# Gated recurrence, short convolution and a sixteen-expert routed feed-forward layer

A Trainium2 kernel in raw Bass, and a series of changes to it. Each change is traced through the code, then its result is given.

Five engine streams run side by side and are ordered by explicit semaphores. Weight chunks land in `raw` buffers, three in the first half and six in the second; the scalar engine writes a rounded high part with `hi`, the vector engine the remainder with `lo`, and the tensor engine multiplies the parts into PSUM banks. In the first half, tile n of a projection goes through `bank[n % 2]` and is read out by the scalar or the vector engine in `evacuate`, while the recurrence levels are interleaved with the chunks. In the second half, tokens are scattered into expert blocks of 128 rows in `xg_dram`, 16 expert blocks and up to 8 overflow blocks are processed in loops, and the results are stored to `yg_dram` and gathered back. The counts awaited in the loops are computed from the block index by helpers such as `count_of` and `store_count`.

## The inputs

The reference program's inputs, by name, type and shape:

~~~text
x_prompt: float32 [1, 512, 1024]
x_sample: float32 [8, 4, 1024]
state_hgrn: float32 [1, 8, 4, 128, 128]
state_conv: float32 [1, 8, 2, 512]
w_in: float32 [1, 1024, 3584]
w_out: float32 [1, 1024, 1024]
lower_bounds: float32 [1, 512]
hgrn_norm_g: float32 [1, 512]
conv_w: float32 [1, 3, 512]
conv_norm_g: float32 [1, 512]
ln1_g: float32 [1, 1024]
ln1_b: float32 [1, 1024]
ln2_g: float32 [1, 1024]
ln2_b: float32 [1, 1024]
w_router: float32 [1024, 16]
router_bias: float32 [16]
w_gate: float32 [1, 16, 1024, 512]
w_up: float32 [1, 16, 1024, 512]
w_down: float32 [1, 16, 512, 1024]
~~~

## The kernel

This version passes the check below. Parts that the changes do not touch are left out, as marked.

~~~python
from contextlib import ExitStack
import numpy as np
import concourse.bass as bass
from concourse import mybir
F32 = mybir.dt.float32
F32R = mybir.dt.float32r
U8 = mybir.dt.uint8
I32 = mybir.dt.int32
U32 = mybir.dt.uint32
ALU = mybir.AluOpType
ACT = mybir.ActivationFunctionType
AX = mybir.AxisListType.X
P = 128
D = 1024
KT = D // P
SEQ, DB, DS = 512, 8, 4
NS = DB * DS
T = SEQ + NS
NTT = (T + P - 1) // P
H = 4
NC = SEQ // P
LEVELS = 7
SLEVELS = 2
CW = 256
N_IN = 3584
NCH = N_IN // CW
NWO = D // CW
UW = 2 + SEQ + DB * (2 + DS)
E, TOPG, FF = 16, 4, 512
NOV = 8
NBLK = E + NOV
ALPHA = float(2 ** 0.25)
LN_EPS, RMS_EPS = 1e-5, 1e-6
ORDER = [("f", 2), ("f", 3), ("q", 0), ("q", 1), ("v", 4), ("v", 5), ("gc", 10), ("gc", 11),
         ("cx", 12), ("cx", 13), ("gb", 8), ("gb", 9), ("g", 6), ("g", 7)]
def out_tiles():
    out = []
    for o, (kind, _) in enumerate(ORDER):
        out += [(kind, o, j) for j in range(NTT if kind == "v" else CW // P)]
    return out
TILES = out_tiles()
BY_DVE = ("cx", "gb")
FIRST_LEVEL_STEP = 6
C_ID, C_TRI, C_BLK, C_ONE, C_RST, C_SM = 0, 128, 256, 384, 512, 512 + T
C_N = C_SM + 80
SM_E16, SM_E128, SM_G4, SM_VAL, SM_SEQ, SM_IOTA = 0, 16, 32, 36, 41, 49
def constants():
    p = np.arange(P)
    c = np.zeros((P, C_N), np.float32)
    c[:, C_ID:C_ID + P] = np.eye(P)
    c[:, C_TRI:C_TRI + P] = p[:, None] < p[None, :]
    c[:, C_BLK:C_BLK + P] = (p[:, None] // 64) == (p[None, :] // 64)
    c[:, C_ONE:C_ONE + P] = 1.0
    t = np.arange(T)
    c[:, C_RST:C_RST + T] = np.where(t < SEQ, t % P != 0, (t - SEQ) % DS != 0)
    s = c[:, C_SM:]
    s[:, SM_E16:SM_E16 + E] = E - np.arange(E)
    s[:, SM_E128:SM_E128 + E] = P * np.arange(E)
    s[:, SM_G4:SM_G4 + TOPG] = TOPG - np.arange(TOPG)
    s[:, SM_VAL:SM_VAL + NTT] = (np.arange(NTT)[None, :] * P + p[:, None]) < T
    s[:, SM_SEQ:SM_SEQ + DB] = (p[:, None] // DS) == np.arange(DB)[None, :]
    s[:, SM_IOTA:SM_IOTA + NOV] = np.arange(NOV)
    m = np.zeros((P, LEVELS, P), np.float32)
    for l in range(LEVELS):
        L = 1 << l
        m[:, l, :] = ((p[:, None] // (2 * L) == p[None, :] // (2 * L)) & (p[:, None] % (2 * L) < L)
                      & (p[None, :] % (2 * L) >= L))
    return c, m.reshape(P, LEVELS * P)
def build(nc, a):
    ctx = ExitStack()
    def sem(name):
        return ctx.enter_context(nc.semaphore(name))
    with ctx:
        xg_dram = nc.dram_tensor("x_by_slot", (NBLK * P, D), F32, kind="Internal").ap()
        yg_dram = nc.dram_tensor("y_by_slot", (NBLK * P, D), F32, kind="Internal").ap()
        FW = 35472
        FA = ctx.enter_context(nc.sbuf_tensor("FA", [P, FW], F32))
        RA = ctx.enter_context(nc.sbuf_tensor("RA", [P, 68 * 256], F32R))
        masks = ctx.enter_context(nc.sbuf_tensor("masks", [P, LEVELS * P], U8))
        itab = ctx.enter_context(nc.sbuf_tensor("itab", [P, 16], I32))
        slot_i = ctx.enter_context(nc.sbuf_tensor("slot_i", [P, 2 * NTT], I32))
        bank = [ctx.enter_context(nc.psum_tensor(f"bank{i}", [P, 512], F32)) for i in range(8)]
        def fa(off, n):
            return FA[:, off:off + n]
# ... lines 85 to 94 left out
        K = 256
# ... lines 96 to 106 left out
        yc = heads(Z0)
        E0 = Z0 + H * T
        ex = [heads(E0), heads(E0 + H * T)]
        AT0 = E0 + 2 * H * T
        att = fa(AT0, H * NC * P).rearrange("p (h c t) -> p h c t", h=H, c=NC)
        att_s = fa(AT0 + H * NC * P, H * NS).rearrange("p (h t) -> p h t", h=H)
# ... lines 113 to 118 left out
        assert SQ0 + 72 + 512 <= FW, (SQ0 + 584, FW)
        k_tok = fa(E0 + H * T, H * NC * P).rearrange("p (h c k) -> p h c k", h=H, c=NC)
        state = fa(E0, NC * H * P).rearrange("p (c h v) -> p c h v", c=NC, h=H)
        k_tok_s = fa(Q0 + H * T, 512).rearrange("p (h k) -> p h k", h=H)
        v_msk = fa(Q0 + H * T + 512, DB * P).rearrange("p (b v) -> p b v", b=DB)
# ... lines 124 to 178 left out
        def wait_evacuated(eng, n):
            if n in act_tiles:
                eng.wait_ge(s_eva, act_tiles.index(n) + 1)
            else:
                eng.wait_ge(s_evd, dve_tiles.index(n) + 1)
        def tiles_of(o):
            return [n for n, t in enumerate(TILES) if t[1] == o]
        def halves(view, L, n):
            w = view[:, :, 0:n].rearrange("p h (n s l) -> p h n s l", s=2, l=L)
            return w[:, :, :, 0, :], w[:, :, :, 1, :], w[:, :, :, 0, L - 1:L]
        def chunk_weights(s, w):
            return split[s][w].rearrange("p (k n) -> p k n", k=KT)
        def tok(tt):
            return slice(tt * P, min((tt + 1) * P, T))
        NP_LEVELS = (LEVELS + 1) * H
        OV_ORDER = (0, 1, 4, 5, 2, 3)
# ... lines 195 to 197 left out
        NE = NTT * E
# ... lines 199 to 206 left out
        def norm_bank(m):
            return bank[[4, 5, 6, 0, 1][m]]
        def raw_use(bi, j):
            return bi if j in (2, 3) else bi + 1
        def gate_count(bi):
            return 2 if isinstance(bi, int) and bi == 0 else 6 * bi + 0
        def up_count(bi):
            return 4 if isinstance(bi, int) and bi == 0 else 6 * bi + 4
        def down_count(bi):
            if isinstance(bi, int) and bi == E - 1:
                return 6 * E
            return 6 * (bi + 1) + 2
        def store_count(bi, par):
            return 8 * (bi - par)
        def count_of(bi, j):
            if isinstance(bi, int) and bi == 0:
                return j + 1 if j < 2 else j - 1
            if isinstance(bi, int) and bi == E:
                return 6 * E - 2 + j - 1
            return 6 * bi + j - 1
        def slot_free_count(bi, j):
            first = isinstance(bi, int) and bi == 0
            if first:
                return count_of(0, 1) if j == 4 else None
            if isinstance(bi, int) and bi == E and j == 3:
                return count_of(E - 1, 3)
            if j >= 3:
                return count_of(bi, j - 3)
            if isinstance(bi, int) and bi == 1 and j == 0:
                return count_of(0, 1)
            return count_of(bi - 1, j + 3)
        @block.sync
        def _(sp):
            sp.dma_start(xn[:, 0:4, :], a["x_prompt"][0].rearrange("(t p) n -> p t n", p=P)).then_inc(s_x, 16)
            sp.dma_start(xn[0:NS, 4, :], a["x_sample"].rearrange("b t n -> (b t) n")).then_inc(s_x, 16)
            sp.dma_start(const, a["const_f32"]).then_inc(s_const, 16)
            pr = sq[:, 0, 0:P]
            sp.dma_start(fa(E0, LEVELS * P), a["const_mask"]).then_inc(s_const, 16)
            sp.dma_start(pr[0:4, :], a["hgrn_norm_g"].rearrange("a (t p) -> (a t) p", p=P)).then_inc(s_par, 16)
            sp.dma_start(pr[4:16, :], a["conv_w"].rearrange("a j (t p) -> (a j t) p", p=P)).then_inc(s_par, 16)
            sp.dma_start(pr[16:20, :], a["conv_norm_g"].rearrange("a (t p) -> (a t) p", p=P)).then_inc(s_par, 16)
            sp.dma_start(pr[20:84, :], a["state_conv"].rearrange("a b j (t p) -> (a b j t) p", p=P)).then_inc(s_par, 16)
            w_in = a["w_in"][0].rearrange("(k p) n -> p k n", p=P)
            w_out = a["w_out"][0].rearrange("(k p) n -> p k n", p=P)
            for c in range(NCH + NWO):
                if c >= 3:
                    sp.wait_ge(s_lo, c - 2)
                src = w_in[:, :, ORDER[c][1] * CW:(ORDER[c][1] + 1) * CW] if c < NCH \
                    else w_out[:, :, (c - NCH) * CW:(c - NCH + 1) * CW]
                sp.dma_start(raw[c % 3].rearrange("p (k n) -> p k n", k=KT), src).then_inc(s_raw[c % 3], 16)
# ... lines 257 to 277 left out
            def gu_src(which, e, c):
                w = w_gu[which][e] if isinstance(e, int) else w_gu[which][bass.ds(e, 1)].squeeze(0)
                return w[c * 512:(c + 1) * 512, :].rearrange("(p t) n -> p (t n)", t=4)
            def d_src(e, c):
                w = a["w_down"][0][e] if isinstance(e, int) else a["w_down"][0][bass.ds(e, 1)].squeeze(0)
                return w[c * 256:(c + 1) * 256, :].rearrange("(p t) n -> p (t n)", t=2)
            def load(slot, src):
                sp.dma_start(raw[slot], src).then_inc(m_raw[slot], 16)
            def moe_loads(bi, e, ep):
                last = isinstance(bi, int) and bi == E
                for j in (2, 3) if last else range(6):
                    sp.wait_ge(m_lo, count_of(bi - 1, j))
                    load(j, gu_src(0, e, j) if j < 2 else d_src(ep, j - 2) if j < 4 else gu_src(1, e, j - 4))
# ... lines 291 to 301 left out
            x_slot = xg_dram.rearrange("(b p) n -> b p n", p=P)
            def load_x(bi, par):
                src = x_slot[bi] if isinstance(bi, int) else x_slot[bass.ds(bi, 1)].squeeze(0)
                sp.dma_start(xg[par], src).then_inc(m_xg[par], 16)
            sp.wait_ge(s_sc, 16 * 2 * NTT)
            load_x(0, 0)
            load_x(1, 1)
            for j in (0, 1, 4, 5):
                sp.wait_ge(m_lo, count_of(0, j))
                load(j, gu_src(j // 4, 1, j % 4))
            sp.wait_ge(m_t, 1)
            load_x(2, 0)
            def load_step(bi, par):
                sp.wait_ge(m_t, bi)
                if not (isinstance(bi, int) and bi == E - 1):
                    load_x(bi + 1, 1 - par)
                moe_loads(bi, bi, bi - 1)
            with sp.Fori(0, (E - 4) // 2) as i:
                load_step(2 * i + 2, 0)
                load_step(2 * i + 3, 1)
            load_step(E - 2, 0)
            load_step(E - 1, 1)
            moe_loads(E, None, E - 1)
            sp.wait_ge(s_slot, 3)
            n_over = sp.value_load(itab[0:1, 0:1], min_val=0, max_val=NOV)
            with sp.Fori(0, NOV // 2) as i:
                for r in range(2):
                    v = 2 * i + r
                    with sp.If(v < n_over):
                        e = sp.value_load(itab[0:1, bass.ds(v + 1, 1)], min_val=0, max_val=E - 1)
                        sp.wait_ge(m_t, E + v)
                        load_x(E + v, r)
                        sp.wait_ge(m_lo, 6 * E + 6 * v)
                        for j in range(2):
                            load(j, gu_src(0, e, j))
                        for j in range(2):
                            load(4 + j, gu_src(1, e, j))
                        for j in range(2):
                            load(2 + j, d_src(e, j))
        @block.gpsimd
        def _(pool):
            nc.gpsimd.memset(fa(U0 + 1024, D), 0.0).then_inc(s_zero, 1)
            pool.wait_ge(s_zero, 1)
            pool.wait_ge(s_xl, 2 * NTT)
            fill_src = fa(U0 + 1024, D).unsqueeze(1).broadcast_to([P, NBLK, D])
            pool.dma_start(xg_dram.rearrange("(b p) n -> p b n", p=P), fill_src).then_inc(s_fill, 16)
            pool.dma_start(yg_dram[E * P:NBLK * P, :].rearrange("(b p) n -> p b n", p=P), fill_src[:, 0:NOV, :]).then_inc(s_fill, 16)
            pool.wait_ge(s_fill, 32)
            pool.wait_ge(s_pt, 1)
            for j in range(4):
                last = nc.gpsimd.memset(u[:, j, 0:2], 0.0)
            last.then_inc(s_upad, 1)
            for n in range(2):
                for tt in range(NTT):
                    rows = NS if tt == NTT - 1 else P
                    if n == 0 and tt == 0:
                        pool.wait_ge(s_slot, 1)
                        pool.wait_ge(s_x1, NTT)
                    pool.indirect_dma_start(
                        out=xg_dram, out_offset=bass.IndirectOffsetOnAxis(ap=slot_i[0:rows, 5 * n + tt:5 * n + tt + 1].bitcast(U32), axis=0),
                        in_=xr[0:rows, tt, :], in_offset=None).then_inc(s_sc, 16)
            y_slot = yg_dram.rearrange("(b p) n -> b p n", p=P)
            def store(bi, par):
                pool.wait_ge(m_ya, bi + 1)
                pool.wait_ge(m_yd, bi + 1)
                dst = y_slot[bi] if isinstance(bi, int) else y_slot[bass.ds(bi, 1)].squeeze(0)
                pool.dma_start(dst, ysb[par]).then_inc(m_st[par], 16)
            with pool.Fori(0, E // 2) as i:
                for par in range(2):
                    store(2 * i + par, par)
            for par in range(2):
                pool.wait_ge(m_st[par], 16 * (E // 2))
            pool.wait_ge(s_slot, 3)
            n_over = pool.value_load(itab[0:1, 0:1], min_val=0, max_val=NOV)
            with pool.Fori(0, NOV // 2) as i:
                for par in range(2):
                    with pool.If(2 * i + par < n_over):
                        store(E + 2 * i + par, par)
                        pool.wait_ge(m_st[par], 16 * (E // 2) + 16 * (i + 1))
            for tt in range(NTT):
                rows = NS if tt == NTT - 1 else P
                for n, dst in enumerate((y_a, y_b)):
                    pool.indirect_dma_start(
                        out=dst[0:rows, tt, :], out_offset=None, in_=yg_dram,
                        in_offset=bass.IndirectOffsetOnAxis(ap=slot_i[0:rows, 5 * n + tt:5 * n + tt + 1].bitcast(U32), axis=0)).then_inc(s_ga, 16)
            for tt in range(NTT):
                pool.wait_ge(s_y1, tt + 1)
                if tt < 4:
                    pool.dma_start(a["out_prompt"][0, tt * P:(tt + 1) * P, :], y_a[:, tt, :]).then_inc(s_out, 16)
                else:
                    pool.dma_start(a["out_sample"].rearrange("b t n -> (b t) n"), y_a[0:NS, tt, :]).then_inc(s_out, 16)
            pool.wait_ge(s_out, 16 * NTT)
            pool.wait_ge(s_cbs, 32)
            pool.wait_ge(s_sto, 16)
            pool.wait_ge(s_stp, 16)
        @block.scalar
        def _(act):
            chain = [0]
            def link(ins):
                chain[0] += 1
                ins.then_inc(s_ac, 1)
                act.wait_ge(s_ac, chain[0])
# ... lines 404 to 410 left out
            nc.scalar.activation(params[:, 0:84], bank[7][:, 0:84], ACT.Copy).then_inc(s_pp, 1)
            def hi(o):
                act.wait_ge(s_raw[o % 3], 16 * (o // 3 + 1))
                if 2 <= o < NCH + 2:
                    act.wait_ge(s_tile, tiles_of(o - 2)[-1] + 1)
                elif o >= NCH + 2:
                    act.wait_ge(s_w, NTT * (o - 1 - NCH))
                nc.scalar.activation(split[o % 2][0], raw[o % 3], ACT.Copy).then_inc(s_hi, 1)
            def evacuate(o):
                for n in tiles_of(o):
                    kind, _, j = TILES[n]
                    if kind in BY_DVE:
                        continue
                    act.wait_ge(s_tile, n + 1)
                    pb, ps = bank[n % 2], bank[2 + n % 2]
                    if kind == "v":
                        rows = P if j < 4 else NS
                        half = ORDER[o][1] - 4
                        nc.scalar.activation(v_tok[0:rows, j, half * CW:(half + 1) * CW], pb[0:rows, 0:CW],
                                             ACT.Copy).then_inc(s_eva, 1)
                        continue
                    h = 2 * (o % 2) + j
                    cols = [(pb[:, :], slice(0, SEQ)), (ps[:, 0:NS], slice(SEQ, T))]
                    if kind == "f":
                        for src, c in cols:
                            nc.scalar.activation(z[:, h, c], src, ACT.Copy)
                        nc.scalar.activation(k[:, h, 0:SEQ], pb[:, :], ACT.Sigmoid, scale=-1.0)
                        nc.scalar.activation(k[:, h, SEQ:T], ps[:, 0:NS], ACT.Sigmoid, scale=-1.0).then_inc(s_eva, 1)
                    elif kind == "gc":
                        if o == 6 and j == 0:
                            act.wait_ge(s_upad, 1)
                        nc.scalar.activation(u[:, h, 2:2 + SEQ], pb[:, :], ACT.Copy)
                        nc.scalar.activation(u[:, h, 2 + SEQ:UW].rearrange("p (b t) -> p b t", b=DB)[:, :, 2:2 + DS],
                                             ps[:, 0:NS].rearrange("p (b t) -> p b t", b=DB), ACT.Copy).then_inc(s_eva, 1)
                    else:
                        dst = q if kind == "q" else sg
                        nc.scalar.activation(dst[:, h, 0:SEQ], pb[:, :], ACT.Silu)
                        nc.scalar.activation(dst[:, h, SEQ:T], ps[:, 0:NS], ACT.Silu).then_inc(s_eva, 1)
            for o in range(NCH + 2):
                if o >= 2:
                    evacuate(o - 2)
                hi(o)
                if o == 5:
                    act.wait_ge(s_abs, 1)
                    link(nc.scalar.activation(ex[0][:, :, :], ex[0][:, :, :], ACT.Exp, scale=-1.0))
                    nc.scalar.activation(ex[0][:, :, :], ex[0][:, :, :], ACT.Ln, bias=1.0).then_inc(s_lnf, 1)
                l = o - FIRST_LEVEL_STEP
                if 0 <= l < LEVELS:
                    act.wait_ge(s_d, l + 1)
                    n = T if l < SLEVELS else SEQ
                    nc.scalar.activation(ex[l % 2][:, :, 0:n], ex[l % 2][:, :, 0:n], ACT.Exp).then_inc(s_e, 1)
            act.wait_ge(s_p, H * LEVELS)
            nc.scalar.activation(ex[1][:, :, :], b[:, :, :], ACT.Exp).then_inc(s_e, 1)
            act.wait_ge(s_d, LEVELS + 1)
            nc.scalar.activation(ex[0][:, :, :], ex[0][:, :, :], ACT.Exp).then_inc(s_e, 1)
            act.wait_ge(s_cbt, 1)
            nc.scalar.activation(cb_out[0:18, :], bank[7][0:18, :], ACT.Copy).then_inc(s_cbo, 1)
            for g in range(2):
# ... lines 469 to 476 left out
                for j in range(4):
                    act.wait_ge(s_cat_f, 8 * g + j + 1)
                    src, row = (yc, 4 + j) if g == 0 else (mix, j)
                    nc.scalar.activation(xT[0][:, row, :], src[:, j, :], ACT.Copy).then_inc(s_cat_h, 1)
            hi(NCH + 2)
            hi(NCH + 3)
            act.wait_ge(s_var, 1)
            nc.scalar.activation(rt[:, 0:NTT], mv1[:, :, 1], ACT.Sqrt, bias=eps_ln).then_inc(s_std, 1)
            act.wait_ge(s_rl, 1)
            nc.scalar.activation(r_p, r_l, ACT.Exp).then_inc(s_re, 1)
            def mhi(bi, j, slot=None):
                act.wait_ge(m_raw[j], 16 * raw_use(bi, j))
                f = slot_free_count(bi, j)
                if f is not None:
                    act.wait_ge(m_use, f)
                nc.scalar.activation(split[j % 3][0], raw[j], ACT.Copy).then_inc(m_hi, 1)
            def x_hi(bi, par):
                for c in range(2):
                    act.wait_ge(m_t, bi + 1)
                    nc.scalar.activation(xgT[par][0][:, 4 * c:4 * c + 4, :], bank[c][:, :].rearrange("p (k t) -> p k t", k=4),
                                         ACT.Copy).then_inc(m_th, 1)
            def h_hi(bi):
                act.wait_ge(m_ht, bi + 1)
                nc.scalar.activation(hT[0][:, :, :], bank[4][:, :].rearrange("p (k t) -> p k t", k=4),
                                     ACT.Copy).then_inc(m_hh, 1)
            def silu(bi):
                act.wait_ge(m_use, gate_count(bi))
                if not (isinstance(bi, int) and bi == 0):
                    act.wait_ge(m_h, bi)
                nc.scalar.activation(silu_g, bank[2][:, :], ACT.Silu).then_inc(m_sg, 1)
            def y_half(bi, par):
                act.wait_ge(m_use, down_count(bi))
                if not (isinstance(bi, int) and bi < 2):
                    act.wait_ge(m_st[par], store_count(bi, par))
                nc.scalar.activation(ysb[par][:, 0:512], bank[5][:, :], ACT.Copy).then_inc(m_ya, 1)
            def step(bi, par):
                first, last = isinstance(bi, int) and bi == 0, isinstance(bi, int) and bi == E - 1
                if not first:
                    mhi(bi, 2)
                    h_hi(bi - 1)
                    mhi(bi, 3)
                mhi(bi, 4)
                silu(bi)
                mhi(bi, 5)
                if not last:
                    mhi(bi + 1, 0)
                if not first:
                    y_half(bi - 1, 1 - par)
                if not last:
                    x_hi(bi + 1, 1 - par)
                    mhi(bi + 1, 1)
            mhi(0, 0)
            mhi(0, 1)
            x_hi(0, 0)
            step(0, 0)
            step(1, 1)
            step(2, 0)
            with act.Fori(0, (E - 4) // 2) as i:
                step(2 * i + 3, 1)
                step(2 * i + 4, 0)
            step(E - 1, 1)
            mhi(E, 2)
            h_hi(E - 1)
            mhi(E, 3)
            y_half(E - 1, 1)
            act.wait_ge(s_slot, 3)
            n_over = act.value_load(itab[0:1, 0:1], min_val=0, max_val=NOV)
            with act.Fori(0, NOV // 2) as i:
                for par in range(2):
                    v = 2 * i + par
                    with act.If(v < n_over):
                        x_hi(E + v, par)
                        for s, j in enumerate(OV_ORDER):
# ... lines 550 to 558 left out
                        act.wait_ge(m_use, 6 * E + 6 * v + 6)
                        act.wait_ge(m_st[par], 16 * (E // 2) + 16 * i)
                        nc.scalar.activation(ysb[par][:, 0:512], bank[5][:, :], ACT.Copy).then_inc(m_ya, 1)
            act.wait_ge(s_fvar, 1)
            nc.scalar.activation(rt[:, 0:NTT], mv1[:, :, 1], ACT.Sqrt, bias=eps_ln).then_inc(s_fstd, 1)
        @block.vector
        def _(dve):
            tt_, ts_, stt = nc.vector.tensor_tensor, nc.vector.tensor_scalar, nc.vector.scalar_tensor_tensor
            chain = [0]
            def link(ins):
                chain[0] += 1
                ins.then_inc(s_dv, 1)
                dve.wait_ge(s_dv, chain[0])
            f = lambda r: r.bitcast(F32)
            nc.vector.memset(eps_rms, RMS_EPS)
            link(nc.vector.memset(eps_ln, LN_EPS))
            dve.wait_ge(s_const, 32)
            link(nc.vector.tensor_copy(masks[:, :], fa(E0, LEVELS * P)))
            for m in range(2 * NTT):
                tt, hf = m // 2, m % 2
                n = P if tt < 4 else NS
                dve.wait_ge(s_xh, m + 1)
                src = bank[4 + m % 2][:, 0:4 * n].rearrange("p (k t) -> p k t", k=4)
                tt_(xT[1][:, 4 * hf:4 * hf + 4, tok(tt)], src, f(xT[0][:, 4 * hf:4 * hf + 4, tok(tt)]),
                    ALU.subtract).then_inc(s_xl, 1)
            def lo(o):
                dve.wait_ge(s_hi, o + 1)
                tt_(split[o % 2][1], raw[o % 3], f(split[o % 2][0]), ALU.subtract).then_inc(s_lo, 1)
            par_g = lambda base, j: params[:, base + j:base + j + 1]
            def evacuate(o):
                for n in tiles_of(o):
                    kind, _, j = TILES[n]
                    if kind not in BY_DVE:
                        continue
                    dve.wait_ge(s_tile, n + 1)
                    pb, ps = bank[n % 2], bank[2 + n % 2]
                    h = 2 * (o % 2) + j
                    if kind == "cx":
                        if o == 8 and j == 0:
                            dve.wait_ge(s_eva, act_tiles.index(tiles_of(7)[1]) + 1)
                            dve.wait_ge(s_pp, 1)
                        us = u[:, h, 2 + SEQ:UW].rearrange("p (b t) -> p b t", b=DB)
                        up = u[:, h, 2:2 + SEQ]
                        tt_(up, up, pb[:, :], ALU.mult)
                        tt_(us[:, :, 2:2 + DS], us[:, :, 2:2 + DS], ps[:, 0:NS].rearrange("p (b t) -> p b t", b=DB),
                            ALU.mult).then_inc(s_evd, 1)
                        link(nc.vector.tensor_copy(us[:, :, 0:2],
                                                   params[:, 20:84].rearrange("p (b j t) -> p b j t", b=DB, j=2)[:, :, :, h]))
                        dve.wait_ge(s_evd, dve_tiles.index(n) + 1)
                        yp, ys = yc[:, h, 0:SEQ], yc[:, h, SEQ:T].rearrange("p (b t) -> p b t", b=DB)
                        ts_(yp, u[:, h, 0:SEQ], par_g(4, h), None, ALU.mult)
                        link(ts_(ys, us[:, :, 0:DS], par_g(4, h), None, ALU.mult))
                        for jj in (1, 2):
                            stt(yp, u[:, h, jj:jj + SEQ], par_g(4 + 4 * jj, h), yp, ALU.mult, ALU.add)
                            link(stt(ys, us[:, :, jj:jj + DS], par_g(4 + 4 * jj, h), ys, ALU.mult, ALU.add))
                        nc.vector.tensor_copy(cb[:, h, 0:2], u[:, h, SEQ:SEQ + 2])
                        nc.vector.tensor_copy(cb[:, h, 2:18].rearrange("p (b t) -> p b t", b=DB),
                                              us[:, :, DS:DS + 2]).then_inc(s_cb, 1)
                    else:
                        tt_(yc[:, h, 0:SEQ], yc[:, h, 0:SEQ], pb[:, :], ALU.mult)
                        tt_(yc[:, h, SEQ:T], yc[:, h, SEQ:T], ps[:, 0:NS], ALU.mult).then_inc(s_evd, 1)
            def exponents(l):
                L, n = 1 << l, T if l < SLEVELS else SEQ
                if l >= 2:
                    dve.wait_ge(s_p, H * l)
                bl, br, mid = halves(b, L, n)
                dl, dr, _ = halves(ex[l % 2], L, n)
                mb = mid.broadcast_to(list(bl.shape))
                tt_(dr, br, mb, ALU.subtract)
                tt_(dl, mb, bl, ALU.subtract).then_inc(s_d, 1)
            def decayed(l):
                L, n = 1 << l, T if l < SLEVELS else SEQ
                dve.wait_ge(s_e, l + 1)
                dl, dr, _ = halves(ex[l % 2], L, n)
                _, qr, _ = halves(q, L, n)
                kl, _, _ = halves(k, L, n)
                tt_(dr, dr, qr, ALU.mult)
                tt_(dl, dl, kl, ALU.mult).then_inc(s_z, 1)
            def take_pairs(li):
                for h in range(H):
# ... lines 639 to 643 left out
                    else:
                        m = masks[:, (li - 1) * P:li * P].unsqueeze(1).broadcast_to([P, NC, P])
                        nc.vector.copy_predicated(att[:, h, :, :], m, src).then_inc(s_pc, 1)
                if li <= SLEVELS:
                    src = bank[7][0:NS, 0:H * NS].rearrange("p (h t) -> p h t", h=H)
                    if li == 0:
                        tt_(att_s[0:NS], src, ident[0:NS, 0:NS].unsqueeze(1).broadcast_to([NS, H, NS]), ALU.mult).then_inc(s_ps, 1)
                    else:
                        m = masks[0:NS, (li - 1) * P:(li - 1) * P + NS].unsqueeze(1).broadcast_to([NS, H, NS])
                        nc.vector.copy_predicated(att_s[0:NS], m, src).then_inc(s_ps, 1)
                    dve.wait_ge(s_ps, li + 1)
                dve.wait_ge(s_pc, H * (li + 1))
            for o_ in range(NCH + 2):
                if o_ >= 2:
                    evacuate(o_ - 2)
                lo(o_)
                if o_ == 4:
                    dve.wait_ge(s_eva, 4)
                    stt(ex[0][:, :, :], z[:, :, :], -1.0, z[:, :, :], ALU.mult, ALU.max).then_inc(s_abs, 1)
                if o_ == 5:
                    dve.wait_ge(s_lnf, 1)
                    link(stt(z[:, :, :], z[:, :, :], 0.0, ex[0][:, :, :], ALU.min, ALU.subtract))
                    for h in range(H):
                        nc.vector.tensor_tensor_scan(b[:, h, :], reset, z[:, h, :], 0.0, ALU.mult, ALU.add).then_inc(s_b, 1)
                    dve.wait_ge(s_b, H)
                l = o_ - FIRST_LEVEL_STEP
                if 0 <= l - 1 < LEVELS:
                    if l == 1:
                        dve.wait_ge(s_eva, 8)
                    decayed(l - 1)
                if 0 <= l - 1 <= LEVELS:
                    take_pairs(l - 1)
                if 0 <= l < LEVELS:
                    exponents(l)
            dve.wait_ge(s_e, LEVELS + 1)
            tt_(q[:, :, :], q[:, :, :], ex[1][:, :, :], ALU.mult).then_inc(s_qx, 1)
            eb = ebl.rearrange("p (h c) -> p h c", h=H)
# ... lines 681 to 686 left out
            last.then_inc(s_d, 1)
            dve.wait_ge(s_e, LEVELS + 2)
            tt_(k[:, :, :], k[:, :, :], ex[0][:, :, :], ALU.mult).then_inc(s_kx, 1)
            for h in range(H):
# ... lines 691 to 757 left out
            def norm_stats(x, out_sem):
                for tt in range(NTT):
                    for g in range(2):
                        nc.vector.bn_stats(stats[:, tt, 6 * g:6 * g + 6], x[:, tt, 512 * g:512 * g + 512]).then_inc(s_dv, 1)
                chain[0] += 2 * NTT
                dve.wait_ge(s_dv, chain[0])
                for tt in range(NTT):
                    last = nc.vector.bn_aggr(mv1[:, tt, :], stats[:, tt, :])
                last.then_inc(out_sem, 1)
            def normalise(x, in_sem, g, out_sem):
                dve.wait_ge(in_sem, 1)
                link(nc.vector.reciprocal(rt[:, 0:NTT], rt[:, 0:NTT]))
                for tt in range(NTT):
                    link(ts_(x[:, tt, :], x[:, tt, :], mv1[:, tt, 0:1], rt[:, tt:tt + 1], ALU.subtract, ALU.mult))
                    link(tt_(x[:, tt, :], x[:, tt, :], ln[:, g, :], ALU.mult))
                    tt_(x[:, tt, :], x[:, tt, :], ln[:, g + 1, :], ALU.add).then_inc(out_sem, 1)
# ... lines 774 to 809 left out
            def first_max(out, vals, mxv, order, n):
                link(tt_(out, vals, bc(mxv, n), ALU.is_equal))
                link(tt_(out, out, order.unsqueeze(1).broadcast_to([P, NTT, n]), ALU.mult))
                link(nc.vector.tensor_reduce(tf[:, 0:NTT], out, AX, ALU.max))
                link(tt_(out, out, bc(tf[:, 0:NTT], n), ALU.is_equal))
# ... lines 815 to 850 left out
            link(nc.vector.tensor_copy(tf[:, 0:1], ob[:, E - 1:E]))
            for v in range(NOV):
                link(ts_(tmp[:, 0:E], ob, float(v), None, ALU.is_le))
                link(nc.vector.tensor_reduce(tf[:, 1 + v:2 + v], tmp[:, 0:E], AX, ALU.add))
            link(ts_(tf[:, 1:1 + NOV], tf[:, 1:1 + NOV], float(E - 1), None, ALU.min))
            nc.vector.tensor_copy(itab[:, 0:1 + NOV], tf[:, 0:1 + NOV]).then_inc(s_slot, 2)
            dve.wait_ge(s_slot, 3)
            def mlo(bi, j):
                dve.wait_ge(m_hi, count_of(bi, j))
                tt_(split[j % 3][1], raw[j], f(split[j % 3][0]), ALU.subtract).then_inc(m_lo, 1)
            def x_lo(bi, par):
                for c in range(2):
                    dve.wait_ge(m_th, 2 * bi + c + 1)
                    tt_(xgT[par][1][:, 4 * c:4 * c + 4, :], bank[c][:, :].rearrange("p (k t) -> p k t", k=4),
                        f(xgT[par][0][:, 4 * c:4 * c + 4, :]), ALU.subtract).then_inc(m_tl, 1)
            def h_lo(bi):
                dve.wait_ge(m_hh, bi + 1)
                tt_(hT[1][:, :, :], bank[4][:, :].rearrange("p (k t) -> p k t", k=4), f(hT[0][:, :, :]),
                    ALU.subtract).then_inc(m_hl, 1)
            def y_half(bi, par):
                dve.wait_ge(m_use, down_count(bi))
                if not (isinstance(bi, int) and bi < 2):
                    dve.wait_ge(m_st[par], store_count(bi, par))
                nc.vector.tensor_copy(ysb[par][:, 512:D], bank[6][:, :]).then_inc(m_yd, 1)
            def hidden(bi):
                dve.wait_ge(m_use, up_count(bi))
                dve.wait_ge(m_sg, bi + 1)
                if not (isinstance(bi, int) and bi == 0):
                    dve.wait_ge(m_ht, bi)
                tt_(hbuf, silu_g, bank[3][:, :], ALU.mult).then_inc(m_h, 1)
            def step(bi, par):
                first, last = isinstance(bi, int) and bi == 0, isinstance(bi, int) and bi == E - 1
                if not first:
                    mlo(bi, 2)
                    h_lo(bi - 1)
                    mlo(bi, 3)
                mlo(bi, 4)
                mlo(bi, 5)
                if not last:
                    mlo(bi + 1, 0)
                if not first:
                    y_half(bi - 1, 1 - par)
                if not last:
                    x_lo(bi + 1, 1 - par)
                    mlo(bi + 1, 1)
                hidden(bi)
            mlo(0, 0)
            mlo(0, 1)
            x_lo(0, 0)
            step(0, 0)
            step(1, 1)
            step(2, 0)
            with dve.Fori(0, (E - 4) // 2) as i:
                step(2 * i + 3, 1)
                step(2 * i + 4, 0)
            step(E - 1, 1)
            mlo(E, 2)
            h_lo(E - 1)
            mlo(E, 3)
            y_half(E - 1, 1)
            dve.wait_ge(s_slot, 3)
            n_over = dve.value_load(itab[0:1, 0:1], min_val=0, max_val=NOV)
            with dve.Fori(0, NOV // 2) as i:
                for par in range(2):
                    v = 2 * i + par
                    with dve.If(v < n_over):
                        x_lo(E + v, par)
                        for s, j in enumerate(OV_ORDER):
# ... lines 919 to 927 left out
                        dve.wait_ge(m_use, 6 * E + 6 * v + 6)
                        dve.wait_ge(m_st[par], 16 * (E // 2) + 16 * i)
                        nc.vector.tensor_copy(ysb[par][:, 512:D], bank[6][:, :]).then_inc(m_yd, 1)
            dve.wait_ge(s_ga, 32 * NTT)
# ... lines 932 to 946 left out
        def _(pe):
            mm, tr = nc.tensor.matmul, nc.tensor.transpose
            pe.wait_ge(s_const, 32)
            pe.wait_ge(s_x, 32)
            for m in range(2 * NTT):
# ... lines 952 to 1116 left out
            def x_turn(bi, par):
                pe.wait_ge(m_xg[par], 8 * (bi - par) + 16)
                if not (isinstance(bi, int) and bi == 0):
                    pe.wait_ge(m_tl, 2 * bi)
                for c in range(2):
                    for t in range(4):
                        last = tr(bank[c][:, t * P:(t + 1) * P], xg[par][:, c * 512 + t:(c + 1) * 512:4], ident)
                last.then_inc(m_t, 1)
            def gate_up(out, par, slot, c, wait):
                pe.wait_ge(m_lo, wait)
                w = [split[slot][i].rearrange("p (t n) -> p t n", t=4) for i in range(2)]
                for t in range(4):
                    kt = 4 * c + t
                    for i, (x_, w_) in enumerate(((0, 0), (0, 1), (1, 0))):
                        last = mm(out[:, :], xgT[par][x_][:, kt, :], w[w_][:, t, :],
                                  start=(kt == 0 and i == 0), stop=(kt == KT - 1 and i == 2))
                last.then_inc(m_use, 1)
# ... lines 1134 to 1143 left out
            def h_turn(bi):
                pe.wait_ge(m_h, bi + 1)
                if not (isinstance(bi, int) and bi == 0):
                    pe.wait_ge(m_hl, bi)
                for kt in range(4):
                    c, t = kt // 2, kt % 2
                    last = tr(bank[4][:, kt * P:(kt + 1) * P], hbuf[:, c * 256 + t:(c + 1) * 256:2], ident)
                last.then_inc(m_ht, 1)
            def down_ready(bi):
                pe.wait_ge(m_hl, bi + 1)
                if not (isinstance(bi, int) and bi == 0):
                    pe.wait_ge(m_ya, bi)
                    pe.wait_ge(m_yd, bi)
            def step(bi, par):
                first, last = isinstance(bi, int) and bi == 0, isinstance(bi, int) and bi == E - 1
                pe.wait_ge(m_tl, 2 * bi + 2)
                if not first:
                    pe.wait_ge(m_sg, bi)
                gate_up(bank[2], par, 0, 0, count_of(bi, 0))
                if not first:
                    h_turn(bi - 1)
                gate_up(bank[2], par, 1, 1, count_of(bi, 1))
                if not first:
                    down_ready(bi - 1)
                    down(2, 0, count_of(bi, 2))
                    down(0, 1, count_of(bi, 3))
                if not last:
                    x_turn(bi + 1, 1 - par)
                gate_up(bank[3], par, 1, 0, count_of(bi, 4))
                gate_up(bank[3], par, 2, 1, count_of(bi, 5))
            x_turn(0, 0)
            step(0, 0)
            step(1, 1)
            step(2, 0)
            with pe.Fori(0, (E - 4) // 2) as i:
                step(2 * i + 3, 1)
                step(2 * i + 4, 0)
            step(E - 1, 1)
            h_turn(E - 1)
            down_ready(E - 1)
            down(2, 0, count_of(E, 2))
            down(0, 1, count_of(E, 3))
            pe.wait_ge(s_slot, 3)
            n_over = pe.value_load(itab[0:1, 0:1], min_val=0, max_val=NOV)
            with pe.Fori(0, NOV // 2) as i:
                for par in range(2):
                    v = 2 * i + par
                    with pe.If(v < n_over):
                        base = 6 * E + 6 * v
                        x_turn(E + v, par)
# ... lines 1194 to 1203 left out
_INS = ["x_prompt", "x_sample", "state_hgrn", "state_conv", "w_in", "w_out", "hgrn_norm_g", "conv_w", "conv_norm_g",
        "ln1_g", "ln1_b", "ln2_g", "ln2_b", "w_router", "router_bias", "w_gate", "w_up", "w_down"]
_OUTS = [("out_prompt", (1, SEQ, D)), ("out_sample", (DB, DS, D)), ("out_hgrn_prompt", (1, 1, H, P, P)),
         ("out_conv_prompt", (1, 1, 2, 512)), ("out_hgrn_sample", (1, DB, H, P, P)), ("out_conv_sample", (1, DB, 2, 512))]
def kernel(**inputs):
    import concourse.bacc as bacc
    from concourse.bass_utils import run_bass_kernel_spmd
    nc = bacc.Bacc("TRN2", target_bir_lowering=False, num_devices=1)
    const_f32, const_mask = constants()
    arrays = {name: np.ascontiguousarray(inputs[name]) for name in _INS}
    arrays["const_f32"], arrays["const_mask"] = const_f32, const_mask
    aps = {name: nc.dram_tensor(name, x.shape, mybir.dt.from_np(x.dtype), kind="ExternalInput").ap()
           for name, x in arrays.items()}
    for name, shape in _OUTS:
        aps[name] = nc.dram_tensor(name, shape, F32, kind="ExternalOutput").ap()
# ... lines 1219 to 1222 left out
~~~

## The check

Each version is built for the chip and then run in the instruction-level simulator with its race detector on. The run must end, and the outputs must be finite and agree with the reference within bounds. A version can fail by a data race (a PSUM bank conflict among them), a semaphore race, a deadlock, NaN or inf, wrong values, a read of memory that it has not written, or a refusal by the build. The simulator fills memory that was never written with NaN and refuses most reads of bytes that still belong to an earlier tile.

## Change 1, to the kernel above

~~~diff
--- before.py
+++ after.py
@@ -447,9 +447,9 @@
                         nc.scalar.activation(dst[:, h, 0:SEQ], pb[:, :], ACT.Silu)
                         nc.scalar.activation(dst[:, h, SEQ:T], ps[:, 0:NS], ACT.Silu).then_inc(s_eva, 1)
             for o in range(NCH + 2):
+                hi(o)
                 if o >= 2:
                     evacuate(o - 2)
-                hi(o)
                 if o == 5:
                     act.wait_ge(s_abs, 1)
                     link(nc.scalar.activation(ex[0][:, :, :], ex[0][:, :, :], ACT.Exp, scale=-1.0))
@@ -529,11 +529,9 @@
             mhi(0, 1)
             x_hi(0, 0)
             step(0, 0)
-            step(1, 1)
-            step(2, 0)
-            with act.Fori(0, (E - 4) // 2) as i:
-                step(2 * i + 3, 1)
-                step(2 * i + 4, 0)
+            with act.Fori(0, (E - 2) // 2) as i:
+                step(2 * i + 1, 1)
+                step(2 * i + 2, 0)
             step(E - 1, 1)
             mhi(E, 2)
             h_hi(E - 1)
@@ -898,11 +896,9 @@
             mlo(0, 1)
             x_lo(0, 0)
             step(0, 0)
-            step(1, 1)
-            step(2, 0)
-            with dve.Fori(0, (E - 4) // 2) as i:
-                step(2 * i + 3, 1)
-                step(2 * i + 4, 0)
+            with dve.Fori(0, (E - 2) // 2) as i:
+                step(2 * i + 1, 1)
+                step(2 * i + 2, 0)
             step(E - 1, 1)
             mlo(E, 2)
             h_lo(E - 1)
@@ -1173,11 +1169,9 @@
                 gate_up(bank[3], par, 2, 1, count_of(bi, 5))
             x_turn(0, 0)
             step(0, 0)
-            step(1, 1)
-            step(2, 0)
-            with pe.Fori(0, (E - 4) // 2) as i:
-                step(2 * i + 3, 1)
-                step(2 * i + 4, 0)
+            with pe.Fori(0, (E - 2) // 2) as i:
+                step(2 * i + 1, 1)
+                step(2 * i + 2, 0)
             step(E - 1, 1)
             h_turn(E - 1)
             down_ready(E - 1)
~~~

The change puts `hi(o)` before `evacuate(o - 2)` on the scalar engine and moves `step(1, 1)` and `step(2, 0)` into the `Fori` loops of three engines. Two things are to be checked: whether the `s_tile` count that `hi(o)` awaits is reachable before `evacuate(o - 2)` runs, for every kind in `ORDER`, and whether the loop-variable forms of `count_of`, `slot_free_count` and `store_count` hold for blocks 1 and 2.

Entry o = 4 of `ORDER` has kind "v", and `out_tiles` gives it `NTT` = 5 tiles, numbers 8 to 12; every chunk before it has two. Tile n uses `bank[n % 2]`, so tiles 8 and 9 fill both banks and tile 10 needs `bank[0]` again. `wait_evacuated` grants that when `s_eva` reaches 9, the count for tile 8.

`hi(6)` awaits `s_tile` at `tiles_of(4)[-1] + 1` = 13, and it now stands before `evacuate(4)`, which reads tile 8 out. `evacuate(0)` to `evacuate(3)` have brought `s_eva` to 8. The scalar engine waits for tile 12, the tensor engine for tile 8's evacuation, and the vector engine's `lo(6)` for a seventh `s_hi` after six `hi` calls.

The expert loops cover blocks 1 to 14 in seven trips. `slot_free_count` gives 4 for block 1, j = 2 and 8 for block 2, j = 0 in either form, and `store_count` gives 0, a wait that is met at once. That place holds, but no engine in the circle reaches it: the kernel deadlocks at `hi(6)`.

Verdict: it deadlocks.

Result: the version deadlocked.

~~~text
DeadlockException: Deadlock detected!
simulate(): machine quiescent with 52 timeline(s) still parked — deadlock:
  core 0 I-1140: parked on SemWait { wait: SyncWait { sync_type: semaphore, id: 107, ant_name: Some("hi_done"), wait_mode: sem_ge_imm, wait_value: Some(7), wait_reg: None }, receive_overhead_ns: 7 }
  core 0 I-1141: parked on DeviceAcquire { device: Engine { engine: DVE, component: WAIT_STAGE }, role: OTHER, parts: DeviceParts { mask: 65535, mode: 0 } }
  core 0 I-1142: parked on DeviceAcquire { device: Engine { engine: DVE, component: WAIT_STAGE }, role: OTHER, parts: DeviceParts { mask: 65535, mode: 0 } }
  core 0 I-1144: parked on DeviceAcquire { device: Engine { engine: DVE, component: WAIT_STAGE }, role: OTHER, parts: DeviceParts { mask: 65535, mode: 0 } }
[cut]
~~~

## Change 2, to the kernel above

~~~diff
--- before.py
+++ after.py
@@ -60,7 +60,7 @@
     s[:, SM_VAL:SM_VAL + NTT] = (np.arange(NTT)[None, :] * P + p[:, None]) < T
     s[:, SM_SEQ:SM_SEQ + DB] = (p[:, None] // DS) == np.arange(DB)[None, :]
     s[:, SM_IOTA:SM_IOTA + NOV] = np.arange(NOV)
-    m = np.zeros((P, LEVELS, P), np.float32)
+    m = np.zeros((P, LEVELS, P), np.uint8)
     for l in range(LEVELS):
         L = 1 << l
         m[:, l, :] = ((p[:, None] // (2 * L) == p[None, :] // (2 * L)) & (p[:, None] % (2 * L) < L)
@@ -241,7 +241,7 @@
             sp.dma_start(xn[0:NS, 4, :], a["x_sample"].rearrange("b t n -> (b t) n")).then_inc(s_x, 16)
             sp.dma_start(const, a["const_f32"]).then_inc(s_const, 16)
             pr = sq[:, 0, 0:P]
-            sp.dma_start(fa(E0, LEVELS * P), a["const_mask"]).then_inc(s_const, 16)
+            sp.dma_start(masks[:, :], a["const_mask"]).then_inc(s_const, 16)
             sp.dma_start(pr[0:4, :], a["hgrn_norm_g"].rearrange("a (t p) -> (a t) p", p=P)).then_inc(s_par, 16)
             sp.dma_start(pr[4:16, :], a["conv_w"].rearrange("a j (t p) -> (a j t) p", p=P)).then_inc(s_par, 16)
             sp.dma_start(pr[16:20, :], a["conv_norm_g"].rearrange("a (t p) -> (a t) p", p=P)).then_inc(s_par, 16)
@@ -311,16 +311,18 @@
                 load(j, gu_src(j // 4, 1, j % 4))
             sp.wait_ge(m_t, 1)
             load_x(2, 0)
-            def load_step(bi, par):
-                sp.wait_ge(m_t, bi)
-                if not (isinstance(bi, int) and bi == E - 1):
-                    load_x(bi + 1, 1 - par)
-                moe_loads(bi, bi, bi - 1)
-            with sp.Fori(0, (E - 4) // 2) as i:
-                load_step(2 * i + 2, 0)
-                load_step(2 * i + 3, 1)
-            load_step(E - 2, 0)
-            load_step(E - 1, 1)
+            with sp.Fori(0, (E - 2) // 2) as i:
+                for r in range(2):
+                    bi = 2 * i + 2 + r
+                    if r == 0:
+                        sp.wait_ge(m_t, bi)
+                        load_x(bi + 1, 1)
+                        moe_loads(bi, bi, bi - 1)
+                    else:
+                        sp.wait_ge(m_t, bi)
+                        with sp.If(i < (E - 2) // 2 - 1):
+                            load_x(bi + 1, 0)
+                        moe_loads(bi, bi, bi - 1)
             moe_loads(E, None, E - 1)
             sp.wait_ge(s_slot, 3)
             n_over = sp.value_load(itab[0:1, 0:1], min_val=0, max_val=NOV)
@@ -345,8 +347,7 @@
             pool.wait_ge(s_xl, 2 * NTT)
             fill_src = fa(U0 + 1024, D).unsqueeze(1).broadcast_to([P, NBLK, D])
             pool.dma_start(xg_dram.rearrange("(b p) n -> p b n", p=P), fill_src).then_inc(s_fill, 16)
-            pool.dma_start(yg_dram[E * P:NBLK * P, :].rearrange("(b p) n -> p b n", p=P), fill_src[:, 0:NOV, :]).then_inc(s_fill, 16)
-            pool.wait_ge(s_fill, 32)
+            pool.wait_ge(s_fill, 16)
             pool.wait_ge(s_pt, 1)
             for j in range(4):
                 last = nc.gpsimd.memset(u[:, j, 0:2], 0.0)
@@ -369,15 +370,16 @@
             with pool.Fori(0, E // 2) as i:
                 for par in range(2):
                     store(2 * i + par, par)
-            for par in range(2):
-                pool.wait_ge(m_st[par], 16 * (E // 2))
             pool.wait_ge(s_slot, 3)
             n_over = pool.value_load(itab[0:1, 0:1], min_val=0, max_val=NOV)
             with pool.Fori(0, NOV // 2) as i:
                 for par in range(2):
                     with pool.If(2 * i + par < n_over):
                         store(E + 2 * i + par, par)
-                        pool.wait_ge(m_st[par], 16 * (E // 2) + 16 * (i + 1))
+                    with pool.Else():
+                        pool.sem_inc(m_st[par], 16)
+            pool.wait_ge(m_st[0], 16 * NBLK // 2)
+            pool.wait_ge(m_st[1], 16 * NBLK // 2)
             for tt in range(NTT):
                 rows = NS if tt == NTT - 1 else P
                 for n, dst in enumerate((y_a, y_b)):
@@ -447,9 +449,9 @@
                         nc.scalar.activation(dst[:, h, 0:SEQ], pb[:, :], ACT.Silu)
                         nc.scalar.activation(dst[:, h, SEQ:T], ps[:, 0:NS], ACT.Silu).then_inc(s_eva, 1)
             for o in range(NCH + 2):
+                hi(o)
                 if o >= 2:
                     evacuate(o - 2)
-                hi(o)
                 if o == 5:
                     act.wait_ge(s_abs, 1)
                     link(nc.scalar.activation(ex[0][:, :, :], ex[0][:, :, :], ACT.Exp, scale=-1.0))
@@ -529,11 +531,9 @@
             mhi(0, 1)
             x_hi(0, 0)
             step(0, 0)
-            step(1, 1)
-            step(2, 0)
-            with act.Fori(0, (E - 4) // 2) as i:
-                step(2 * i + 3, 1)
-                step(2 * i + 4, 0)
+            with act.Fori(0, (E - 2) // 2) as i:
+                step(2 * i + 1, 1)
+                step(2 * i + 2, 0)
             step(E - 1, 1)
             mhi(E, 2)
             h_hi(E - 1)
@@ -572,8 +572,6 @@
             f = lambda r: r.bitcast(F32)
             nc.vector.memset(eps_rms, RMS_EPS)
             link(nc.vector.memset(eps_ln, LN_EPS))
-            dve.wait_ge(s_const, 32)
-            link(nc.vector.tensor_copy(masks[:, :], fa(E0, LEVELS * P)))
             for m in range(2 * NTT):
                 tt, hf = m // 2, m % 2
                 n = P if tt < 4 else NS
@@ -654,9 +652,9 @@
                     dve.wait_ge(s_ps, li + 1)
                 dve.wait_ge(s_pc, H * (li + 1))
             for o_ in range(NCH + 2):
+                lo(o_)
                 if o_ >= 2:
                     evacuate(o_ - 2)
-                lo(o_)
                 if o_ == 4:
                     dve.wait_ge(s_eva, 4)
                     stt(ex[0][:, :, :], z[:, :, :], -1.0, z[:, :, :], ALU.mult, ALU.max).then_inc(s_abs, 1)
@@ -898,11 +896,9 @@
             mlo(0, 1)
             x_lo(0, 0)
             step(0, 0)
-            step(1, 1)
-            step(2, 0)
-            with dve.Fori(0, (E - 4) // 2) as i:
-                step(2 * i + 3, 1)
-                step(2 * i + 4, 0)
+            with dve.Fori(0, (E - 2) // 2) as i:
+                step(2 * i + 1, 1)
+                step(2 * i + 2, 0)
             step(E - 1, 1)
             mlo(E, 2)
             h_lo(E - 1)
@@ -1173,11 +1169,9 @@
                 gate_up(bank[3], par, 2, 1, count_of(bi, 5))
             x_turn(0, 0)
             step(0, 0)
-            step(1, 1)
-            step(2, 0)
-            with pe.Fori(0, (E - 4) // 2) as i:
-                step(2 * i + 3, 1)
-                step(2 * i + 4, 0)
+            with pe.Fori(0, (E - 2) // 2) as i:
+                step(2 * i + 1, 1)
+                step(2 * i + 2, 0)
             step(E - 1, 1)
             h_turn(E - 1)
             down_ready(E - 1)
~~~

The change loads `masks` directly as uint8, rolls the expert loops, drops the `yg_dram` fill, reworks the `m_st` waits, and puts `hi` and `lo` before their `evacuate` calls. Two things are to be checked: whether `hi(o)` can see its `s_tile` count before `evacuate(o - 2)` runs, and whether each `m_st[par]` wait still implies landed stores with `pool.sem_inc` in the `Else` branch.

`hi(o)` awaits `s_tile` at `tiles_of(o - 2)[-1] + 1`. For two-tile chunks both tiles fit in `bank[0]` and `bank[1]` before either is read out. Chunk 4 is a "v" chunk with five tiles, 8 to 12, so `hi(6)` asks for 13. Tile 10 returns to tile 8's bank, for which `wait_evacuated` requires `s_eva` at 9; it stands at 8 after `evacuate(3)`. The ninth increment belongs to `evacuate(4)`, placed behind `hi(6)`. So `hi(6)` needs tile 12, tile 12 follows tile 10, and tile 10 needs `evacuate(4)`. The vector engine joins at `lo(6)`, which wants `s_hi` at 7 and sees 6.

By the change's count, each parity of `m_st` is to get 8 × 16 = 128 from the expert stores and 16 from each of four overflow trips, by a store or by `pool.sem_inc`. The final wait, `16 * NBLK // 2` = 192, is the whole sum and so includes every store. Trips with `v < n_over` come first, so no `Else` increment precedes a taken trip's wait on its parity. The circle at `hi(6)` closes long before these waits are reached.

Verdict: it deadlocks.

Result: the version deadlocked.

~~~text
DeadlockException: Deadlock detected!
simulate(): machine quiescent with 52 timeline(s) still parked — deadlock:
  core 0 I-1101: parked on SemWait { wait: SyncWait { sync_type: semaphore, id: 107, ant_name: Some("hi_done"), wait_mode: sem_ge_imm, wait_value: Some(7), wait_reg: None }, receive_overhead_ns: 7 }
  core 0 I-1102: parked on DeviceAcquire { device: Engine { engine: DVE, component: WAIT_STAGE }, role: OTHER, parts: DeviceParts { mask: 65535, mode: 0 } }
  core 0 I-1103: parked on DeviceAcquire { device: Engine { engine: DVE, component: WAIT_STAGE }, role: OTHER, parts: DeviceParts { mask: 65535, mode: 0 } }
  core 0 I-1105: parked on DeviceAcquire { device: Engine { engine: DVE, component: WAIT_STAGE }, role: OTHER, parts: DeviceParts { mask: 65535, mode: 0 } }
[cut]
~~~

## Change 3, to the kernel above

~~~diff
--- before.py
+++ after.py
@@ -60,7 +60,7 @@
     s[:, SM_VAL:SM_VAL + NTT] = (np.arange(NTT)[None, :] * P + p[:, None]) < T
     s[:, SM_SEQ:SM_SEQ + DB] = (p[:, None] // DS) == np.arange(DB)[None, :]
     s[:, SM_IOTA:SM_IOTA + NOV] = np.arange(NOV)
-    m = np.zeros((P, LEVELS, P), np.float32)
+    m = np.zeros((P, LEVELS, P), np.uint8)
     for l in range(LEVELS):
         L = 1 << l
         m[:, l, :] = ((p[:, None] // (2 * L) == p[None, :] // (2 * L)) & (p[:, None] % (2 * L) < L)
@@ -241,7 +241,7 @@
             sp.dma_start(xn[0:NS, 4, :], a["x_sample"].rearrange("b t n -> (b t) n")).then_inc(s_x, 16)
             sp.dma_start(const, a["const_f32"]).then_inc(s_const, 16)
             pr = sq[:, 0, 0:P]
-            sp.dma_start(fa(E0, LEVELS * P), a["const_mask"]).then_inc(s_const, 16)
+            sp.dma_start(masks[:, :], a["const_mask"]).then_inc(s_const, 16)
             sp.dma_start(pr[0:4, :], a["hgrn_norm_g"].rearrange("a (t p) -> (a t) p", p=P)).then_inc(s_par, 16)
             sp.dma_start(pr[4:16, :], a["conv_w"].rearrange("a j (t p) -> (a j t) p", p=P)).then_inc(s_par, 16)
             sp.dma_start(pr[16:20, :], a["conv_norm_g"].rearrange("a (t p) -> (a t) p", p=P)).then_inc(s_par, 16)
@@ -311,16 +311,18 @@
                 load(j, gu_src(j // 4, 1, j % 4))
             sp.wait_ge(m_t, 1)
             load_x(2, 0)
-            def load_step(bi, par):
-                sp.wait_ge(m_t, bi)
-                if not (isinstance(bi, int) and bi == E - 1):
-                    load_x(bi + 1, 1 - par)
-                moe_loads(bi, bi, bi - 1)
-            with sp.Fori(0, (E - 4) // 2) as i:
-                load_step(2 * i + 2, 0)
-                load_step(2 * i + 3, 1)
-            load_step(E - 2, 0)
-            load_step(E - 1, 1)
+            with sp.Fori(0, (E - 2) // 2) as i:
+                for r in range(2):
+                    bi = 2 * i + 2 + r
+                    if r == 0:
+                        sp.wait_ge(m_t, bi)
+                        load_x(bi + 1, 1)
+                        moe_loads(bi, bi, bi - 1)
+                    else:
+                        sp.wait_ge(m_t, bi)
+                        with sp.If(i < (E - 2) // 2 - 1):
+                            load_x(bi + 1, 0)
+                        moe_loads(bi, bi, bi - 1)
             moe_loads(E, None, E - 1)
             sp.wait_ge(s_slot, 3)
             n_over = sp.value_load(itab[0:1, 0:1], min_val=0, max_val=NOV)
@@ -345,8 +347,7 @@
             pool.wait_ge(s_xl, 2 * NTT)
             fill_src = fa(U0 + 1024, D).unsqueeze(1).broadcast_to([P, NBLK, D])
             pool.dma_start(xg_dram.rearrange("(b p) n -> p b n", p=P), fill_src).then_inc(s_fill, 16)
-            pool.dma_start(yg_dram[E * P:NBLK * P, :].rearrange("(b p) n -> p b n", p=P), fill_src[:, 0:NOV, :]).then_inc(s_fill, 16)
-            pool.wait_ge(s_fill, 32)
+            pool.wait_ge(s_fill, 16)
             pool.wait_ge(s_pt, 1)
             for j in range(4):
                 last = nc.gpsimd.memset(u[:, j, 0:2], 0.0)
@@ -447,9 +448,9 @@
                         nc.scalar.activation(dst[:, h, 0:SEQ], pb[:, :], ACT.Silu)
                         nc.scalar.activation(dst[:, h, SEQ:T], ps[:, 0:NS], ACT.Silu).then_inc(s_eva, 1)
             for o in range(NCH + 2):
+                hi(o)
                 if o >= 2:
                     evacuate(o - 2)
-                hi(o)
                 if o == 5:
                     act.wait_ge(s_abs, 1)
                     link(nc.scalar.activation(ex[0][:, :, :], ex[0][:, :, :], ACT.Exp, scale=-1.0))
@@ -529,11 +530,9 @@
             mhi(0, 1)
             x_hi(0, 0)
             step(0, 0)
-            step(1, 1)
-            step(2, 0)
-            with act.Fori(0, (E - 4) // 2) as i:
-                step(2 * i + 3, 1)
-                step(2 * i + 4, 0)
+            with act.Fori(0, (E - 2) // 2) as i:
+                step(2 * i + 1, 1)
+                step(2 * i + 2, 0)
             step(E - 1, 1)
             mhi(E, 2)
             h_hi(E - 1)
@@ -572,8 +571,6 @@
             f = lambda r: r.bitcast(F32)
             nc.vector.memset(eps_rms, RMS_EPS)
             link(nc.vector.memset(eps_ln, LN_EPS))
-            dve.wait_ge(s_const, 32)
-            link(nc.vector.tensor_copy(masks[:, :], fa(E0, LEVELS * P)))
             for m in range(2 * NTT):
                 tt, hf = m // 2, m % 2
                 n = P if tt < 4 else NS
@@ -898,11 +895,9 @@
             mlo(0, 1)
             x_lo(0, 0)
             step(0, 0)
-            step(1, 1)
-            step(2, 0)
-            with dve.Fori(0, (E - 4) // 2) as i:
-                step(2 * i + 3, 1)
-                step(2 * i + 4, 0)
+            with dve.Fori(0, (E - 2) // 2) as i:
+                step(2 * i + 1, 1)
+                step(2 * i + 2, 0)
             step(E - 1, 1)
             mlo(E, 2)
             h_lo(E - 1)
@@ -1173,11 +1168,9 @@
                 gate_up(bank[3], par, 2, 1, count_of(bi, 5))
             x_turn(0, 0)
             step(0, 0)
-            step(1, 1)
-            step(2, 0)
-            with pe.Fori(0, (E - 4) // 2) as i:
-                step(2 * i + 3, 1)
-                step(2 * i + 4, 0)
+            with pe.Fori(0, (E - 2) // 2) as i:
+                step(2 * i + 1, 1)
+                step(2 * i + 2, 0)
             step(E - 1, 1)
             h_turn(E - 1)
             down_ready(E - 1)
~~~

The change loads `masks` directly as uint8, rolls the expert loops on four engines, drops the `yg_dram` fill, and puts `hi(o)` before `evacuate(o - 2)` on the scalar engine. Two things are to be checked: whether the `masks` load is ordered before `copy_predicated` reads it without the vector engine's own `s_const` wait, and whether every `s_tile` count awaited in `hi(o)` is reachable before `evacuate(o - 2)`.

The `const_mask` load now writes `masks[:, :]` and adds 16 to `s_const`, as the `const` load does. The tensor engine's stream begins with `pe.wait_ge(s_const, 32)`, so its tile counts in `s_tile` come after both loads. The scalar engine waits for `s_tile` before each `s_eva` increment, and the vector engine executes `dve.wait_ge(s_eva, 4)` at `o_ == 4`. `copy_predicated` first runs in `take_pairs(1)`, at `o_` = 8. The load is ordered before that read.

`hi(6)` awaits `s_tile` at `tiles_of(4)[-1] + 1`. Chunk 4 has kind "v" and tiles 8 to 12, so the count is 13. Tiles 8 and 9 occupy `bank[0]` and `bank[1]`; tile 10 needs `bank[0]`, which `wait_evacuated` releases at `s_eva` 9. After `evacuate(3)` the count is 8, and `evacuate(4)` now follows `hi(6)`. The scalar engine waits on tile 12, the tensor engine waits on the scalar engine's ninth evacuation, and `lo(6)` waits for `s_hi` at 7 while it is 6. The kernel deadlocks there, before any mask is read.

Verdict: it deadlocks.

Result: the version deadlocked.

~~~text
DeadlockException: Deadlock detected!
simulate(): machine quiescent with 52 timeline(s) still parked — deadlock:
  core 0 I-1113: parked on SemWait { wait: SyncWait { sync_type: semaphore, id: 107, ant_name: Some("hi_done"), wait_mode: sem_ge_imm, wait_value: Some(7), wait_reg: None }, receive_overhead_ns: 7 }
  core 0 I-1114: parked on DeviceAcquire { device: Engine { engine: DVE, component: WAIT_STAGE }, role: OTHER, parts: DeviceParts { mask: 65535, mode: 0 } }
  core 0 I-1115: parked on DeviceAcquire { device: Engine { engine: DVE, component: WAIT_STAGE }, role: OTHER, parts: DeviceParts { mask: 65535, mode: 0 } }
  core 0 I-1117: parked on DeviceAcquire { device: Engine { engine: DVE, component: WAIT_STAGE }, role: OTHER, parts: DeviceParts { mask: 65535, mode: 0 } }
[cut]
~~~

## Change 4, to the kernel above

~~~diff
--- before.py
+++ after.py
@@ -345,8 +345,7 @@
             pool.wait_ge(s_xl, 2 * NTT)
             fill_src = fa(U0 + 1024, D).unsqueeze(1).broadcast_to([P, NBLK, D])
             pool.dma_start(xg_dram.rearrange("(b p) n -> p b n", p=P), fill_src).then_inc(s_fill, 16)
-            pool.dma_start(yg_dram[E * P:NBLK * P, :].rearrange("(b p) n -> p b n", p=P), fill_src[:, 0:NOV, :]).then_inc(s_fill, 16)
-            pool.wait_ge(s_fill, 32)
+            pool.wait_ge(s_fill, 16)
             pool.wait_ge(s_pt, 1)
             for j in range(4):
                 last = nc.gpsimd.memset(u[:, j, 0:2], 0.0)
@@ -529,11 +528,9 @@
             mhi(0, 1)
             x_hi(0, 0)
             step(0, 0)
-            step(1, 1)
-            step(2, 0)
-            with act.Fori(0, (E - 4) // 2) as i:
-                step(2 * i + 3, 1)
-                step(2 * i + 4, 0)
+            with act.Fori(0, (E - 2) // 2) as i:
+                step(2 * i + 1, 1)
+                step(2 * i + 2, 0)
             step(E - 1, 1)
             mhi(E, 2)
             h_hi(E - 1)
@@ -898,11 +895,9 @@
             mlo(0, 1)
             x_lo(0, 0)
             step(0, 0)
-            step(1, 1)
-            step(2, 0)
-            with dve.Fori(0, (E - 4) // 2) as i:
-                step(2 * i + 3, 1)
-                step(2 * i + 4, 0)
+            with dve.Fori(0, (E - 2) // 2) as i:
+                step(2 * i + 1, 1)
+                step(2 * i + 2, 0)
             step(E - 1, 1)
             mlo(E, 2)
             h_lo(E - 1)
@@ -1173,11 +1168,9 @@
                 gate_up(bank[3], par, 2, 1, count_of(bi, 5))
             x_turn(0, 0)
             step(0, 0)
-            step(1, 1)
-            step(2, 0)
-            with pe.Fori(0, (E - 4) // 2) as i:
-                step(2 * i + 3, 1)
-                step(2 * i + 4, 0)
+            with pe.Fori(0, (E - 2) // 2) as i:
+                step(2 * i + 1, 1)
+                step(2 * i + 2, 0)
             step(E - 1, 1)
             h_turn(E - 1)
             down_ready(E - 1)
~~~

The change removes the zero fill of the overflow rows of `yg_dram`, lowers the `s_fill` wait to 16, and rolls steps 1 and 2 into the `Fori` loops of three engines. Two things are to be checked: whether every `yg_dram` row that the final gathers read has been written by `store`, and whether the loop-variable semaphore counts for blocks 1 and 2 equal those of the unrolled steps.

Scatters and gathers index with the same `slot_i` columns, `5 * n + tt`, so a gathered row is one that received a token. `store` writes whole blocks: 0 to 15 in `pool.Fori(0, E // 2)`, and `E + v` for `v < n_over`. An overflow block needs 128 earlier rows of its expert, and 2 × 544 = 1088 rows allow at most 8, which is `NOV`. In the kernel above an unstored row would have fed zeros to a token and broken agreement with the reference. The queue waits for 128 on each `m_st[par]`, then `16 * (E // 2) + 16 * (i + 1)` per overflow store; the Trainium skill ("DMA: Bandwidth & Descriptors") says the full count means landed data. The one remaining fill supplies the awaited 16 of `s_fill`.

Seven trips cover blocks 1 to 14 with unchanged parity. `count_of(1, j)` is `6 + j - 1` in both forms. `slot_free_count` gives 4 for block 1, j = 2 and 8 for block 2, j = 0; `down_count(0)` is 8. `store_count` is 0 for blocks 0 and 1, so the added waits are met at once.

Verdict: it passes the check.

Result: the version passed the check.

## Change 5, on top of change 4

~~~diff
--- before.py
+++ after.py
@@ -345,7 +345,8 @@
             pool.wait_ge(s_xl, 2 * NTT)
             fill_src = fa(U0 + 1024, D).unsqueeze(1).broadcast_to([P, NBLK, D])
             pool.dma_start(xg_dram.rearrange("(b p) n -> p b n", p=P), fill_src).then_inc(s_fill, 16)
-            pool.wait_ge(s_fill, 16)
+            pool.dma_start(yg_dram[E * P:NBLK * P, :].rearrange("(b p) n -> p b n", p=P), fill_src[:, 0:NOV, :]).then_inc(s_fill, 16)
+            pool.wait_ge(s_fill, 32)
             pool.wait_ge(s_pt, 1)
             for j in range(4):
                 last = nc.gpsimd.memset(u[:, j, 0:2], 0.0)
@@ -651,9 +652,9 @@
                     dve.wait_ge(s_ps, li + 1)
                 dve.wait_ge(s_pc, H * (li + 1))
             for o_ in range(NCH + 2):
+                lo(o_)
                 if o_ >= 2:
                     evacuate(o_ - 2)
-                lo(o_)
                 if o_ == 4:
                     dve.wait_ge(s_eva, 4)
                     stt(ex[0][:, :, :], z[:, :, :], -1.0, z[:, :, :], ALU.mult, ALU.max).then_inc(s_abs, 1)
~~~

The change restores the zero fill of the overflow rows of `yg_dram` with its `s_fill` wait of 32, and puts `lo(o_)` before `evacuate(o_ - 2)` on the vector engine. Two things are to be checked: whether the `s_hi` count that `lo(o_)` awaits is reachable before the vector engine's `evacuate(o_ - 2)`, and whether `split[o % 2][1]` is no longer being read when `lo` overwrites it.

`lo(o_)` awaits `s_hi` at `o_ + 1`. On the scalar engine `hi(o)` follows that engine's own `evacuate(o - 2)`, so the five tiles of each "v" chunk are drained before it. The vector engine drains chunks 8 to 11, with two tiles each: 22 to 29. `hi(10)` needs tiles 22 and 23, whose banks held tiles 20 and 21, drained by the scalar engine. `hi(11)` needs tiles 24 and 25, whose banks the vector engine's `evacuate(8)` freed one iteration earlier, at `o_` = 10. The same step serves `hi(12)`, `hi(13)` and `hi(14)` through `evacuate(9)`, `evacuate(10)` and `evacuate(11)`. Every awaited count is reachable.

For `o` from 2 to 15, `hi(o)` waits until `s_tile` counts the last tile of chunk `o - 2`, the chunk that used `split[o % 2]`. The Trainium skill ("TensorE: Matmul & The Clock Gate") states that matmuls complete in program order, so its weight reads are over when `lo` writes. `evacuate` reads banks, not `split`. The two fills give `s_fill` 16 each, matching the wait for 32 before the scatters and overflow stores.

Verdict: it passes the check.

Result: the version passed the check.
